# A change to a kernel

A Trainium2 kernel in Tile for eight cores. Each change is traced through the code before it is run; then its result is given, and at the end why.

## The inputs

From the reference program:

~~~python
D_MODEL = 1024
BATCH = 1
SEQ = 1024
DEPTH = 1
D_MIX = D_MODEL
MLA_HEADS = 4
MLA_NOPE = 128
MLA_ROPE = 64
MLA_QK = MLA_NOPE + MLA_ROPE
MLA_V = 128
MLA_Q_LORA = 384
MLA_KV_LORA = 256
DIFF_HEADS = 4
DIFF_DQK = 64
DIFF_DV = 2 * DIFF_DQK
IN_MLA = MLA_Q_LORA + MLA_KV_LORA + MLA_ROPE
IN_DIFF_Q = DIFF_HEADS * 2 * DIFF_DQK
IN_DIFF_V = DIFF_HEADS * DIFF_DV
IN_COLS = IN_MLA + 2 * IN_DIFF_Q + IN_DIFF_V
ROPE_THETA = 10000.0
Q_BLOCK = 128
RMS_EPS = 1e-6
PEER_HEADS = 8
PEER_NKEYS = 128
PEER_EXPERTS = PEER_NKEYS * PEER_NKEYS
PEER_DK_HALF = 128
PEER_TOPK = 16
PEER_CHUNK = 128
ADA_INIT = 0.2
kernel_name = "hybrid_mla_diffattn_peer_adaln"
_drawn_inputs = setup_float32
def setup_float32(seed: int = 0) -> dict:
    key = jax.random.key(0)
    keys = iter(jax.random.split(key, 40))
    def nrm(shape, scale):
        return jax.random.normal(next(keys), shape, jnp.float32) * scale
    def gain(shape):
        return 1.0 + nrm(shape, 0.02)
    L = DEPTH
    return {
        'x': nrm((BATCH, SEQ, D_MODEL), 1.0),
        'c': nrm((BATCH, D_MODEL), 1.0),
        'ada_w': nrm((L, D_MODEL, 6 * D_MODEL), ADA_INIT * D_MODEL ** -0.5),
        'ada_b': nrm((L, 6 * D_MODEL), 0.02),
        'norm1_g': gain((L, D_MODEL)),
        'w_in': nrm((L, D_MODEL, IN_COLS), D_MODEL ** -0.5),
        'mla_q_lat_g': gain((L, MLA_Q_LORA)),
        'mla_w_q_up': nrm((L, MLA_Q_LORA, MLA_HEADS * MLA_QK), MLA_Q_LORA ** -0.5),
        'mla_kv_lat_g': gain((L, MLA_KV_LORA)),
        'mla_w_kv_up': nrm((L, MLA_KV_LORA, MLA_HEADS * (MLA_NOPE + MLA_V)), MLA_KV_LORA ** -0.5),
        'mla_q_g': gain((L, MLA_QK)),
        'mla_k_g': gain((L, MLA_QK)),
        'diff_q_g': gain((L, DIFF_DQK)),
        'diff_k_g': gain((L, DIFF_DQK)),
        'diff_lq1': nrm((L, DIFF_DQK), 0.1),
        'diff_lk1': nrm((L, DIFF_DQK), 0.1),
        'diff_lq2': nrm((L, DIFF_DQK), 0.1),
        'diff_lk2': nrm((L, DIFF_DQK), 0.1),
        'diff_subln_g': gain((L, DIFF_DV)),
        'w_out': nrm((L, D_MIX, D_MODEL), D_MIX ** -0.5),
        'norm2_g': gain((L, D_MODEL)),
        'peer_w_q': nrm((L, D_MODEL, PEER_HEADS * 2 * PEER_DK_HALF), D_MODEL ** -0.5),
        'peer_sub_keys': nrm((L, PEER_HEADS, 2, PEER_NKEYS, PEER_DK_HALF), PEER_DK_HALF ** -0.5),
        'peer_u': nrm((L, PEER_EXPERTS, D_MODEL), D_MODEL ** -0.5),
        'peer_v': nrm((L, PEER_EXPERTS, D_MODEL), PEER_HEADS ** -0.5),
    }
def setup_float32(seed=0):
    import zlib
    import numpy as np
    out = dict(_drawn_inputs(seed))
    spreads = {}
    factors = {'ada_b': 3.459,
     'norm1_g': 8.0,
     'mla_q_lat_g': 8.0,
     'mla_w_q_up': 6.224,
     'mla_kv_lat_g': 8.0,
     'mla_w_kv_up': 3.774,
     'mla_q_g': 8.0,
     'mla_k_g': 8.0,
     'diff_q_g': 8.0,
     'diff_k_g': 8.0,
     'diff_lq1': 64.0,
     'diff_lk1': 8.0,
     'diff_lq2': 8.0,
     'diff_lk2': 4.58,
     'diff_subln_g': 59.139,
     'norm2_g': 8.0,
     'peer_u': 2.927}
    for name, (base, spread) in spreads.items():
        noise = np.random.default_rng([zlib.crc32(name.encode()), seed]).standard_normal(out[name].shape)
        drawn = base * np.exp(spread * noise) if base else spread * noise
        out[name] = __import__('jax').numpy.asarray(drawn.astype(out[name].dtype))
    for name, factor in factors.items():
        out[name] = (out[name] * factor).astype(out[name].dtype)
    return out
def setup_inputs():
    return {k: jnp.asarray(v).astype(jnp.bfloat16) for k, v in setup_float32(0).items()}
~~~

## The kernel

This version passes the check below. Parts that the changes do not touch are left out, as marked.

~~~python
import math
import numpy as np
from concourse import mybir
import concourse.bass as bass
from concourse.masks import make_identity
F32 = mybir.dt.float32
BF = mybir.dt.bfloat16
FH = mybir.dt.float16
I32 = mybir.dt.int32
ALU = mybir.AluOpType
AF = mybir.ActivationFunctionType
AX = mybir.AxisListType
ET = mybir.EngineType
G = [list(range(8))]
# ... lines 15 to 29 left out
def kernel(tc, ins, outs):
    nc = tc.nc
    V, S, PO, PE, SY = nc.vector, nc.scalar, nc.gpsimd, nc.tensor, nc.sync
# ... lines 33 to 35 left out
    def after(bi, other, how=SYNC):
        tc.add_manual_dep(bi.ins, other.ins.name, how, reason="order")
    chain = []
    def bulk(out, in_):
# ... lines 40 to 42 left out
        chain.append(bi)
    def exchange(dst, src, stream=None, **kw):
        with tc.collective(replica_groups=G, shared_outs=[dst], sems=1, stream=stream) as cc:
            inc = cc.remote_dma_broadcast_einops(dst, src, remote_sem=cc.sems[0], **kw)
            cc.wait_inc(cc.sems[0], inc, acquire=[dst])
    rope_d = nc.inline_tensor(rope_np(), name="rope_tab")
    with tc.sbuf_pool(name="per", bufs=1) as per, tc.psum_pool(name="psum", bufs=1) as pp:
        def big(shape, dt=F32):
            return pp.tile(shape, dt, name="big", tag="big", bufs=2)
        def us(shape, dt=F32):
            return pp.tile(shape, dt, name="us", tag="us", bufs=2)
        def sm(shape, dt=F32):
            return pp.tile(shape, dt, name="sm", tag="sm", bufs=2)
        idF = per.tile([128, 128], F32, name="idF")
        idB = per.tile([128, 128], BF, name="idB")
        idH = per.tile([128, 128], FH, name="idH")
# ... lines 59 to 71 left out
        iotaB = per.tile([128, 128], BF, name="iotaB")
        V.tensor_copy(iotaB[:], iotaI[:])
# ... lines 74 to 76 left out
        h2T = per.tile([128, 2, 8, 64], FH, name="h2T")
        modall = per.tile([128, 8, 6], F32, name="modall")
        prm = per.tile([128, 38], F32, name="prm")
        epsT = per.tile([128, 1], F32, name="epsT")
        V.memset(epsT[:], EPS)
        wA = per.tile([128, 8, 2240], BF, name="wA", tag="A")
        skT = per.tile([128, 16, 128], BF, name="skT")
# ... lines 84 to 89 stand in the diff
            crow = f1.tile([8, 128], BF, name="crow")
            SY.dma_start(out=crow[:], in_=ins["c"][0].rearrange("(b p) -> b p", p=128))
            ada = []
# ... lines 93 to 99 stand in the diff
            for nm, n in (("ada_b", 6), ("norm1_g", 8), ("norm2_g", 8), ("mla_q_lat_g", 3),
                          ("mla_kv_lat_g", 2), ("diff_subln_g", 1)):
                SY.dma_start(out=prow[off:off + n, :], in_=ins[nm][0].rearrange("(b p) -> b p", p=128))
                off += n
            SY.dma_start(out=prow[28:29, :], in_=ins["mla_q_g"][0:1, 0:128])
            SY.dma_start(out=prow[29:30, :], in_=ins["mla_k_g"][0:1, 0:128])
            xt = f1.tile([128, 1024], BF, name="xt")
            xo = fr.tile([128, 1024], BF, name="xo")
            pid = PO.partition_id()
            PO.dma_start(out=xt[:], in_=ins["x"][0, bass.ds(pid * 128, 128), :])
            rope = f1.tile([128, 64], F32, name="rope")
            PO.dma_start(out=rope[:], in_=rope_d[bass.ds(pid * 128, 128), :])
            gq = f1.tile([128, 4, 64], BF, name="gq")
            for i, src in enumerate((ins["diff_q_g"][0:1, :], ins["diff_k_g"][0:1, :],
                                     ins["mla_q_g"][0:1, 128:192], ins["mla_k_g"][0:1, 128:192])):
                PO.dma_start(out=gq[:, i, :], in_=src.to_broadcast([128, 64]))
            w_in_v = ins["w_in"][0].rearrange("(b p) n -> p b n", p=128)
            wqu = f1.tile([128, 3, 768], BF, name="wqu")
            wku = f1.tile([128, 2, 1024], BF, name="wku")
# ... lines 119 to 122 left out
            bulk(wqu[:], ins["mla_w_q_up"][0].rearrange("(b p) n -> p b n", p=128))
            bulk(wku[:], ins["mla_w_kv_up"][0].rearrange("(b p) n -> p b n", p=128))
            for i in range(4):
                bulk(wA[:, :, 1216 + 256 * i:1472 + 256 * i], w_in_v[:, :, 1216 + 256 * i:1472 + 256 * i])
            lq = f1.tile([128, 4, 64], BF, name="lq")
            for i, nm in enumerate(("diff_lq1", "diff_lk1", "diff_lq2", "diff_lk2")):
                PO.dma_start(out=lq[:, i, :], in_=ins[nm][0:1, :].to_broadcast([128, 64]))
# ... lines 130 to 136 stand in the diff
            PE.transpose(psc[:], crow[:], idB[0:8, 0:8])
            silu = f1.tile([128, 8], FH, name="silu")
            S.activation(silu[:], psc[:], AF.Silu)
            psm = sm([128, 6])
            for b in range(6):
                for k in range(8):
                    PE.matmul(psm[:, b:b + 1], lhsT=ada[b // 2][:, k, (b % 2) * 128:(b % 2) * 128 + 128], rhs=silu[:, k:k + 1],
                              start=(k == 0), stop=(k == 7))
            ps = sm([128, 30], BF)
            PE.transpose(ps[:], prow[:], idB[0:30, 0:30])
            V.tensor_copy(prm[:, 0:30], ps[:])
            adab, n1g, n2g = prm[:, 0:6], prm[:, 6:14], prm[:, 14:22]
            modm = fr.tile([128, 6], F32, name="modm")
            V.tensor_add(modm[:], psm[:], adab)
            exchange(modall[:], modm[:], repeat="R p f -> S p R f")
            mod = modall[:].rearrange("p r f -> p (r f)")
# ... lines 153 to 160 stand in the diff
            def rsqrt_newton(y, x, t):
                V.tensor_scalar(out=x, in0=x, scalar1=EPS, scalar2=None, op0=ALU.add)
                V.tensor_scalar(out=t.bitcast(I32), in0=x.bitcast(I32), scalar1=1, scalar2=None,
                                op0=ALU.logical_shift_right)
                V.tensor_scalar(out=y.bitcast(I32), in0=t.bitcast(I32), scalar1=-1.0, scalar2=float(0x5F3759DF),
                                op0=ALU.mult, op1=ALU.add)
                for _ in range(2):
# ... lines 168 to 170 left out
            xh = f1.tile([128, 1024], FH, name="xh")
# ... lines 172 to 174 left out
            psx = [sm([128, 4, 128], FH) for _ in range(2)]
            for b in range(8):
                PE.transpose(psx[b // 4][:, b % 4, :], xh[:, b * 128:(b + 1) * 128], idH[:])
            a1 = f1.tile([128, 8], F32, name="a1")
            V.scalar_tensor_tensor(out=a1[:], in0=sc1, scalar=1.0, in1=n1g, op0=ALU.add, op1=ALU.mult)
            hT = f1.tile([128, 8, 128], FH, name="hT")
# ... lines 181 to 185 left out
            lamt = f1.tile([128, 8], F32, name="lamt")
            jk = f1.tile([128, 704], BF, name="jk")
# ... lines 188 to 192 left out
            nlam = fr.tile([128, 1], F32, name="nlam")
            V.tensor_scalar(out=nlam[:], in0=lamt[:, 4:5], scalar1=-1.0, scalar2=-0.2, op0=ALU.mult, op1=ALU.add)
            Cg = f1.tile([128, 4, 64], F32, name="Cg")
            Sg = f1.tile([128, 4, 64], F32, name="Sg")
            gs = f1.tile([128, 4, 64], F32, name="gs")
# ... lines 198 to 200 left out
            cosb = rope[:, 0:32].unsqueeze(1).to_broadcast([128, 4, 32])
            sinb = rope[:, 32:64].unsqueeze(1).to_broadcast([128, 4, 32])
# ... lines 203 to 207 left out
            qkg = f1.tile([128, 1], F32, name="qkg")
# ... lines 209 to 211 left out
            snd = f1.tile([128, 8, SL], FH, name="snd")
# ... lines 213 to 216 left out
            PO.memset(snd[:, 0:4, 642:643], 1.0)
            V.tensor_scalar(out=snd[:, 4:8, 642:643], in0=prm[:, 27:28].unsqueeze(1).to_broadcast([128, 4, 1]),
                            scalar1=0.8, scalar2=None, op0=ALU.mult)
            def proj(dst, lo, hi):
                for k in range(8):
                    PE.matmul(dst, lhsT=hT[:, k, :], rhs=wA[:, k, lo:hi], start=(k == 0), stop=(k == 7))
            ropeo = f1.tile([128, 5, 64], FH, name="ropeo")
# ... lines 224 to 231 stand in the diff
                sa = Sg[:, ci:ci + 1, 0:32].to_broadcast([128, n, 32])
                sb = Sg[:, ci:ci + 1, 32:64].to_broadcast([128, n, 32])
                eng.tensor_mul(m1v, xin, cb)
                eng.tensor_mul(m2v[:, :, 0:32], xin[:, :, 32:64], sa)
                eng.tensor_mul(m2v[:, :, 32:64], xin[:, :, 0:32], sb)
                eng.tensor_add(out, m1v, m2v)
# ... lines 238 to 241 left out
            def diff_norm(w, pD, eng):
                sd = f1.tile([128, 512], F32, name="sd", tag="sd", bufs=2)
# ... lines 244 to 248 left out
                xd = f1.tile([128, 512], F32, name="xd", tag="sd", bufs=2)
                xdv = xd[:].rearrange("p (h d) -> p h d", h=8)
                V.tensor_tensor(out=xdv, in0=pDv, in1=st[:, a + 16:a + 24].unsqueeze(2).to_broadcast([128, 8, 64]),
                                op=ALU.mult)
                do_rope(dqk[:, 8 * w:8 * w + 8, :], xdv, 8, w, eng)
            def tr4(src4, s0, idx, scale=None, eng=None):
                p_ = sm([128, 4, 128], FH)
                for h in range(4):
                    PE.transpose(p_[:, h, :], src4[h], idH[:])
                dst = snd[:, s0:s0 + 4, idx * 128:(idx + 1) * 128]
                if scale is not None:
                    V.tensor_scalar(out=dst, in0=p_[:], scalar1=scale, scalar2=None, op0=ALU.mult)
                elif eng is S:
                    S.copy(dst, p_[:])
                else:
                    V.tensor_copy(dst, p_[:])
            xT = fr.tile([128, 8, 128], BF, name="xT")
# ... lines 266 to 272 stand in the diff
                if e // 2 not in ut:
                    load_u(e // 2)
                t = ut[e // 2]
                pu = us([128, 8, 128], BF)
                for b in range(8):
                    PE.transpose(pu[:, b, :], t[:, e % 2, b * 128:(b + 1) * 128], idB[:])
                if eng is V:
                    V.tensor_copy(uT[:, :, e, :], pu[:])
                else:
                    S.copy(uT[:, :, e, :], pu[:])
            def fill_x():
                pxt = us([128, 8, 128], BF)
                for b in range(8):
                    PE.transpose(pxt[:, b, :], xo[:, b * 128:(b + 1) * 128], idB[:])
                S.copy(xT[:], pxt[:])
            def fill_sk(g_):
                pk = us([128, 8, 128], BF)
# ... lines 290 to 296 stand in the diff
                pA = big([128, 1024])
                proj(pA[:, 0:384], 0, 384)
                proj(pA[:, 512:832], 384, 704)
                pD0 = diff_proj(0)
                S.activation(jk[:, 0:384], pA[:, 0:384], AF.Square, scale=384.0 ** -0.5, accum_out=st[:, 2:3])
                S.activation(jk[:, 384:640], pA[:, 512:768], AF.Square, scale=1.0 / 16.0, accum_out=st[:, 3:4])
                S.activation(jk[:, 640:704], pA[:, 768:832], AF.Square, scale=1.0 / 8.0, accum_out=st[:, 4:5])
                rsqrt_pool(st[:, 5:8], st[:, 2:5])
                lat = f1.tile([128, 640], FH, name="lat")
                V.tensor_scalar(out=lat[:, 0:384], in0=pA[:, 0:384], scalar1=st[:, 5:6], scalar2=None, op0=ALU.mult)
                S.mul(lat[:, 384:640], pA[:, 512:768], st[:, 6:7])
                psl = sm([128, 5, 128], FH)
                for b in range(5):
                    PE.transpose(psl[:, b, :], lat[:, b * 128:(b + 1) * 128], idH[:])
                latT = f1.tile([128, 5, 128], FH, name="latT")
# ... lines 312 to 314 left out
                pQ = big([128, 1024])
                for lo, hi in ((0, 512), (512, 768)):
                    for k in range(3):
                        PE.matmul(pQ[:, lo:hi], lhsT=latT[:, k, :], rhs=wqu[:, k, lo:hi], start=(k == 0), stop=(k == 2))
                V.tensor_scalar(out=pe[:, 4, :], in0=pA[:, 768:832], scalar1=st[:, 7:8], scalar2=None, op0=ALU.mult)
                pK = big([128, 1024])
                for lo, hi in ((0, 512), (512, 1024)):
                    for k in range(2):
                        PE.matmul(pK[:, lo:hi], lhsT=latT[:, 3 + k, :], rhs=wku[:, k, lo:hi], start=(k == 0), stop=(k == 1))
# ... lines 324 to 336 stand in the diff
                pD1 = diff_proj(1)
                rsqrt_newton(st[:, 20:32], st[:, 8:20], tt[:, 8:20])
                V.tensor_tensor(out=pe[:, 0:4, :], in0=pQv[:, :, 128:192],
                                in1=st[:, 24:28].unsqueeze(2).to_broadcast([128, 4, 64]), op=ALU.mult)
                do_rope(ropeo[:, 0:4, :], pe[:, 0:4, :], 4, 2, PO)
                do_rope(ropeo[:, 4:5, :], pe[:, 4:5, :], 1, 3, PO)
                qn = f1.tile([128, 4, 128], FH, name="qn")
                V.tensor_tensor(out=qn[:], in0=pQv[:, :, 0:128],
                                in1=st[:, 20:24].unsqueeze(2).to_broadcast([128, 4, 128]), op=ALU.mult)
                kn = f1.tile([128, 4, 128], FH, name="kn")
                V.tensor_tensor(out=kn[:], in0=pKv[:, :, 0:128],
# ... lines 348 to 358 stand in the diff
                tr4([dqf[:, h, :] for h in range(4)], 4, 0, eng=S)
                pr_ = sm([64, 5, 128], FH)
                for h in range(5):
                    PE.transpose(pr_[:, h, :], ropeo[:, h, :], idH[:])
                V.tensor_copy(snd[0:64, 0:4, 384:512], pr_[:, 0:4, :])
# ... lines 364 to 377 stand in the diff
            wq = per.tile([128, 8, 2048], BF, name="wq", tag="A")
            wq_v = ins["peer_w_q"][0].rearrange("(b p) n -> p b n", p=128)
            flg = fr.tile([128, 8], F32, name="flg")
            V.tensor_copy(flg[:, 0:3], rcv[:, 0, 640:643])
            rowm, fdiff, gcol = flg[:, 0:1], flg[:, 1:2], flg[:, 2:3]
            V.tensor_mul(flg[:, 3:4], fdiff, nlam[:])
# ... lines 384 to 387 left out
            q0m = at.tile([128, 8, 128], FH, name="q0m")
            q1m = at.tile([128, 8, 128], FH, name="q1m")
            V.tensor_scalar(out=q0m[:], in0=rcv[:, :, 0:128], scalar1=rowm, scalar2=None, op0=ALU.mult)
            V.tensor_scalar(out=q1m[:], in0=rcv[:, :, 0:128], scalar1=flg[:, 5:6], scalar2=None, op0=ALU.mult)
            a2 = fr.tile([128, 8], F32, name="a2")
            V.scalar_tensor_tensor(out=a2[:], in0=sc2, scalar=1.0, in1=n2g, op0=ALU.add, op1=ALU.mult)
            last_exp = [None]
            mid = at.tile([128, 4, 16], F32, name="mid")
            def bd(ap, w=64):
                return ap.unsqueeze(2).to_broadcast([128, 8, w])
            class Tile_:
                pass
            def s1S(qi):
# ... lines 401 to 403 left out
                o_.sg = at.tile([128, 16], F32, name="sg", tag="sg", bufs=3)
                o_.St = []
                if n <= 512:
                    bt = big([128, 2, 512])
                    o_.St = [bt[:, w, 0:n] for w in range(2)]
                    o_.bt = bt
                else:
                    o_.St = [big([128, 1024])[:, 0:n] for w in range(2)]
                for w in range(2):
                    for c0 in range(0, nk, 4):
# ... lines 414 to 416 left out
                        if w == 0:
                            PE.matmul(o, lhsT=q0m[:, qi, :], rhs=rcv[:, c0:c1, 128:256], start=True, stop=False)
                            PE.matmul(o, lhsT=rcv[:, qi, 384:512], rhs=rcv[:, c0:c1, 512:640],
                                      start=False, stop=not last)
                        else:
                            PE.matmul(o, lhsT=q1m[:, qi, :], rhs=rcv[:, c0:c1, 128:256], start=True, stop=not last)
                        if last:
                            PE.matmul(o_.St[w][:, qi * 128:n], lhsT=idB[:], rhs=maskB[:], start=False, stop=True)
                return o_
            def s1M(o_, ws=(0, 1)):
                sa, n = o_.sg, o_.n
                if ws[0] == 0:
                    o_.P = at.tile([128, 2, 1024], BF, name="P", tag="P", bufs=2)
# ... lines 430 to 436 left out
            def s2a(o_):
# ... lines 438 to 441 left out
                dg = at.tile([128, 128], BF, name="dg", tag="dg", bufs=2)
                V.tensor_scalar(out=dg[:], in0=idB[:], scalar1=sa[:, 6:7], scalar2=None, op0=ALU.mult)
                o_.PT = at.tile([128, 8, 128], BF, name="PT", tag="PT", bufs=2)
                for c0 in range(0, nk, 4):
                    c1 = min(c0 + 4, nk)
                    pt = sm([128, 4, 128])
                    for kb in range(c0, c1):
                        PE.matmul(pt[:, kb - c0, :], lhsT=o_.P[:, 0, kb * 128:(kb + 1) * 128], rhs=idB[:],
                                  start=True, stop=False)
                        PE.matmul(pt[:, kb - c0, :], lhsT=o_.P[:, 1, kb * 128:(kb + 1) * 128], rhs=dg[:],
                                  start=False, stop=True)
                    S.copy(o_.PT[:, c0:c1, :], pt[:, 0:c1 - c0, :])
            def s2b(o_):
                sa, nk = o_.sg, o_.qi + 1
                po = sm([128, 128])
                for kb in range(nk):
                    PE.matmul(po[:], lhsT=o_.PT[:, kb, :], rhs=rcv[:, kb, 256:384].bitcast(BF),
                              start=(kb == 0), stop=(kb == nk - 1))
                of = at.tile([128, 128], F32, name="of", tag="of", bufs=2)
# ... lines 461 to 465 left out
                o_.ob = at.tile([128, 128], BF, name="ob", tag="ob", bufs=2)
                V.tensor_scalar(out=o_.ob[:], in0=of[:], scalar1=sa[:, 10:11], scalar2=None, op0=ALU.mult)
            def s2c(o_, snd2):
                pot = sm([128, 128], BF)
                PE.transpose(pot[:], o_.ob[:], idB[:])
# ... lines 471 to 473 left out
            def mix(snd2):
                mixT = at.tile([128, 8, 64], BF, name="mixT", tag="mixT", bufs=1)
# ... lines 476 to 478 left out
            def res1(h, mixT):
                pX = sm([128, 8, 64])
                for b in range(8):
                    for k in range(8):
                        PE.matmul(pX[:, b, :], lhsT=w_out[:, k, b * 128:(b + 1) * 128], rhs=mixT[:, k, :],
                                  start=(k == 0), stop=(k == 7))
                x2v = x2T[:, :, 64 * h:64 * h + 64]
                t1 = rs["t1"] = at.tile([128, 8, 64], F32, name="t1", tag="t1")
                V.tensor_tensor(out=t1[:], in0=pX[:], in1=bd(g1), op=ALU.mult)
                V.tensor_tensor(out=x2v, in0=t1[:], in1=xT[:, :, 64 * h:64 * h + 64], op=ALU.add)
                sqb = rs["sqb"] = at.tile([128, 8, 64], BF, name="sqb", tag="sqb")
                S.activation(sqb[:], x2v, AF.Square)
            def res2(h):
                x2v = x2T[:, :, 64 * h:64 * h + 64]
                sqb, t1 = rs["sqb"], rs["t1"]
                pss = sm([128, 64])
                for b in range(8):
                    PE.matmul(pss[:], lhsT=onesB[:], rhs=sqb[:, b, :], start=(b == 0), stop=(b == 7))
                nw = at.tile([128, 3, 64], F32, name="nw", tag="nw")
                V.tensor_copy(nw[:, 0, :], pss[:])
                rsqrt_newton(nw[:, 1, :], nw[:, 0, :], nw[:, 2, :])
                t2 = at.tile([128, 8, 64], F32, name="t2", tag="t2")
                V.tensor_tensor(out=t2[:], in0=x2v, in1=nw[:, 1:2, :].to_broadcast([128, 8, 64]), op=ALU.mult)
# ... lines 502 to 518 stand in the diff
                snB = at.tile([128, 8, 64], BF, name="snd2", tag="snd2", bufs=2)
                t3 = s1S(3)
                t2_ = s1S(2)
# ... lines 522 to 533 stand in the diff
                s2a(t1_)
                s1M(t0_)
                s2c(t2_, snA)
                s2b(t1_)
                s2a(t0_)
                s2c(t1_, snA)
                s2b(t0_)
                t7 = s1S(7)
# ... lines 542 to 548 stand in the diff
                t6 = s1S(6)
                s1M(t6, (0,))
                res2(0)
                s1M(t6, (1,))
                fill_u(12, S)
                s2b(t7)
                fill_u(13, V)
                s2a(t6)
                s2c(t7, snB)
                fill_u(14, S)
                t5 = s1S(5)
                s2b(t6)
                fill_u(15, V)
                s1M(t5)
                s2c(t6, snB)
                u_tile(0, 0, ID)
                s2a(t5)
                t4 = s1S(4)
                u_tile(0, 1, ID)
                s1M(t4)
                s2b(t5)
                u_tile(0, 2, ID)
                s2a(t4)
                s2c(t5, snB)
                u_tile(0, 3, ID)
                s2b(t4)
                u_tile(0, 4, ID)
                s2c(t4, snB)
                mB = mix(snB)
                u_tile(0, 5, ID)
# ... lines 579 to 582 left out
                u_tile(0, 6, AF.Gelu)
                res2(1)
                gelu_fix(4, 6)
        for h in range(8):
            bulk(wq[:, h, :], wq_v[:, h, :])
        at.release()
        fr.release()
        if True:
            lTs = []
            Grs = []
            bk = tc.alloc_tile_pool(name="back", bufs=1, side="right", reuse_waits="tile")
            keys = {}
            def tkA(h):
                qT = bk.tile([128, 16, 64], FH, name="qT", tag="qT", bufs=2)
                pq = big([128, 16, 64])
                for hp in range(16):
                    for k in range(8):
                        PE.matmul(pq[:, hp, :], lhsT=wq[:, k, hp * 128:(hp + 1) * 128], rhs=h2T[:, h, k, :],
                                  start=(k == 0), stop=(k == 7))
                S.copy(qT[:], pq[:])
                keys[h] = qT
            def tkB(h):
                qT = keys[h]
                v16 = bk.tile([128, 8, 16], F32, name="v16", tag="v16")
                pS = big([128, 8, 128])
                for hh in range(2):
                    for j in range(8):
                        hp = 8 * hh + j
                        PE.matmul(pS[64 * hh:64 * hh + 64, j, :], lhsT=qT[:, hp, :], rhs=skT[:, hp, :],
                                  start=True, stop=True)
                key = bk.tile([128, 8, 128], F32, name="key", tag="x2k")
# ... lines 614 to 624 stand in the diff
                V.tensor_scalar(out=ii[:, :, 0, :], in0=vi[:, :, 0, :], scalar1=127, scalar2=7,
                                op0=ALU.bitwise_and, op1=ALU.logical_shift_left)
                V.tensor_scalar(out=ii[:, :, 1, :], in0=vi[:, :, 1, :], scalar1=127, scalar2=None, op0=ALU.bitwise_and)
                cand = bk.tile([128, 4, 50], F32, name="cand", tag="cand")
                eid = bk.tile([128, 4, 50], I32, name="eid", tag="eid")
                o = 0
                for a0, a1_, nb in ((0, 1, 16), (1, 2, 8), (2, 3, 5), (3, 4, 4), (4, 5, 3), (5, 8, 2), (8, 16, 1)):
                    na = a1_ - a0
                    for t, d, op in ((vv, cand, ALU.add), (ii, eid, ALU.bitwise_or)):
                        if nb == 1:
                            V.tensor_tensor(out=d[:, :, o:o + na], in0=t[:, :, 0, a0:a1_],
                                            in1=t[:, :, 1, 0:1].to_broadcast([128, 4, na]), op=op)
                        else:
                            for i, a in enumerate(range(a0, a1_)):
                                V.tensor_tensor(out=d[:, :, o + nb * i:o + nb * i + nb],
                                                in0=t[:, :, 0, a:a + 1].to_broadcast([128, 4, nb]),
                                                in1=t[:, :, 1, 0:nb], op=op)
                    o += na * nb
                mx = bk.tile([128, 4], F32, name="mx", tag="mx")
                V.tensor_scalar(out=mx[:], in0=cand[:, :, 0], scalar1=2.0 ** -6, scalar2=None, op0=ALU.add)
                pk_ = bk.tile([128, 4, 50], F32, name="pk_", tag="pk_")
                V.tensor_tensor(out=cand[:], in0=cand[:], in1=mx[:].unsqueeze(2).to_broadcast([128, 4, 50]),
                                op=ALU.subtract)
# ... lines 648 to 658 stand in the diff
                                op1=ALU.logical_shift_right)
                V.tensor_scalar(out=tmpi[:, 1, :], in0=pki, scalar1=127, scalar2=None, op0=ALU.bitwise_and)
                V.tensor_scalar(out=tmpi[:, 2, :], in0=pki, scalar1=-16384, scalar2=None, op0=ALU.bitwise_and)
                lst = bk.tile([128, 3, 64], F32, name="lst", tag="lst")
                V.tensor_copy(lst[:, 0:2, :], tmpi[:, 0:2, :])
                keys[h] = (tmpi, lst)
            def tkB2(h):
                tmpi, lst = keys[h]
                pex = bk.tile([128, 4, 16], F32, name="pex", tag="pex")
                S.activation(pex[:], tmpi[:, 2, :].bitcast(F32).rearrange("p (h k) -> p h k", h=4), AF.Exp)
                zz = bk.tile([128, 8], F32, name="zz", tag="zz")
                V.tensor_reduce(out=zz[:, 0:4], in_=pex[:], axis=AX.X, op=ALU.add)
                V.reciprocal(zz[:, 4:8], zz[:, 0:4])
                V.tensor_tensor(out=lst[:, 2, :].rearrange("p (h k) -> p h k", h=4), in0=pex[:],
                                in1=zz[:, 4:8].unsqueeze(2).to_broadcast([128, 4, 16]), op=ALU.mult)
                keys[h] = lst
            def tkC(h):
                lst = keys[h]
                plt = sm([128, 3, 64])
                for i in range(3):
# ... lines 679 to 712 stand in the diff
            g2b = bk.tile([128, 8, 128], F32, name="g2b")
            g2f = g2b[:].rearrange("p b d -> p (b d)")
            def prep_out():
                pg2 = big([128, 8, 128])
                for b in range(8):
                    dgm = bk.tile([128, 128], F32, name="dgm", tag="dgm", bufs=2)
                    V.tensor_scalar(out=dgm[:], in0=idF[:], scalar1=g2[:, b:b + 1], scalar2=None, op0=ALU.mult)
                    PE.matmul(pg2[:, b, :], lhsT=onesF[:], rhs=dgm[:], start=True, stop=True)
                V.tensor_copy(g2b[:], pg2[:])
                x2p = big([128, 8, 128])
                for b in range(8):
                    PE.transpose(x2p[:, b, :], x2T[:, b, :], idF[:])
                x2k = cur["x2k"] = bk.tile([128, 1024], F32, name="x2k", tag="x2k")
                S.copy(x2k[:], x2p[:].rearrange("p b d -> p (b d)"))
            GE = AF.Gelu
            vS_ = []
            def load_v():
                vS = per.tile([128, 16, 1024], BF, name="vS", tag="A")
                v_v = ins["peer_v"][0].rearrange("(n p) d -> p n d", p=128)
                for i in range(8):
                    bulk(vS[:, 2 * i:2 * i + 2, :], v_v[:, 2 * i:2 * i + 2, :])
                vS_.append(vS)
            vt = {}
# ... lines 736 to 744 stand in the diff
                vt[p] = py, ys, yr
# ... lines 746 to 752 stand in the diff
                V.tensor_tensor(out=ys[:, hf * 512:(hf + 1) * 512], in0=py[:, hf * 512:(hf + 1) * 512],
                                in1=g2f[:, hf * 512:(hf + 1) * 512], op=ALU.mult)
            def vrs(p, c0, wid):
                _, ys, yr = vt[p]
                ysv, yrv = ys[:, c0:c0 + wid], yr[:, c0:c0 + wid]
                with tc.collective(replica_groups=G, shared_outs=[yrv], shared_ins=[ysv], sems=1, stream="rs") as cc:
# ... lines 759 to 761 left out
            def vfin(p, c0, wid):
                yr = vt[p][2]
                yrv = yr[:, c0:c0 + wid]
                if c0 == 0:
                    x2r = bk.tile([16, 1024], F32, name="x2r", tag="x2r", bufs=1)
                    oa = bk.tile([16, 8, 1024], BF, name="oa", tag="oa", bufs=1)
                    vt[p] += (x2r, oa)
                    SY.dma_start(out=x2r[:], in_=cur["x2k"][16 * p:16 * p + 16, :])
# ... lines 770 to 774 left out
                exchange(oav, yrv, stream="ag", repeat="R p f -> S p R f")
                SY.dma_start(out=out_v[p // 4, p % 4][:, :, c0:c0 + wid], in_=oav)
            with tc.manual_schedule(engines={ET.PE, ET.DVE, ET.Activation}):
                tkA(0)
                u_tile(0, 7, GE)
                tkB(0)
# ... lines 781 to 825 stand in the diff
                        if hf == 0 and p > 0:
                            vfin(p - 1, 0, 1024)
                    if p < 7:
                        vrs(p, 0, 1024)
                vfin(7, 0, 512)
                vfin(7, 512, 512)
        bk.release()
        mg.release()
        mu.release()
~~~

## The check

Each version is built for the chip and then run in the instruction-level simulator with its race detector on. The run must end, and the outputs must be finite and agree with the reference within bounds. A version can fail by a data race, a semaphore race, a deadlock, NaN or inf, wrong values, a read of memory that it has not written, or a refusal by the build. The simulator fills memory that was never written with NaN and refuses most reads of bytes that still belong to an earlier tile. Tile gives a tile its slot at its first write; tiles of one tag take their slots in the order in which the code first writes them, while other ready work may be reordered; a deadlock over slots is found when the kernel is built.

## Change 1, to the kernel above

~~~diff
--- before.py
+++ after.py
@@ -84,6 +84,7 @@
         h2x = [per.tile([128, 8, 512], FH, name=f"h2x{i}") for i in range(2)]
         mu = tc.alloc_tile_pool(name="mu", bufs=1, side="left")
         uT = mu.tile([128, 8, 16, 128], BF, name="uT")
+        mg = tc.alloc_tile_pool(name="mg", bufs=1, side="left")
         fr = tc.alloc_tile_pool(name="front", bufs=1, side="right")
         f1 = tc.alloc_tile_pool(name="front1", bufs=1, side="left")
         if True:
@@ -93,7 +94,7 @@
             ada_v = ins["ada_w"][0].rearrange("(b p) n -> p b n", p=128)
             prow = f1.tile([30, 128], BF, name="prow")
             for h in range(3):
-                a_ = fr.tile([128, 8, 256], BF, name="ada", tag="ust", bufs=3)
+                a_ = mg.tile([128, 8, 256], BF, name="ada", tag="ust", bufs=8)
                 SY.dma_start(out=a_[:], in_=ada_v[:, :, 256 * h:256 * h + 256])
                 ada.append(a_)
             off = 0
@@ -130,7 +131,6 @@
             for i in range(2):
                 PO.dma_start(out=xo[64 * i:64 * i + 64, :], in_=ins["x"][0, bass.ds(pid * 64 + 512 * i, 64), :])
             u_v = ins["peer_u"][0].rearrange("(n p) d -> p n d", p=128)
-            w_out = fr.tile([128, 8, 1024], BF, name="w_out")
             w_out_v = ins["w_out"][0].rearrange("(b p) n -> p b n", p=128)
             sk_rows = fr.tile([128, 16, 128], BF, name="sk_rows")
             psc = sm([128, 8], BF)
@@ -153,8 +153,9 @@
             sh1, sc1, g1, sh2, sc2, g2 = [mod[:, 8 * i:8 * i + 8] for i in range(6)]
             st = f1.tile([128, 64], F32, name="st")
             tt = f1.tile([128, 64], F32, name="tt")
-            def f4(shape=(128, 1024), dt=F32):
-                return f1.tile(list(shape), dt, name="f4", tag="f4", bufs=2)
+            def f4(w, tag):
+                shape, dt = [128, w], F32
+                return f1.tile(list(shape), dt, name="f4", tag=tag, bufs=1)
             def rsqrt_pool(y, x):
                 PO.tensor_scalar(out=x, in0=x, scalar1=EPS, scalar2=None, op0=ALU.add)
                 PO.tensor_tensor(out=y, in0=x, in1=mhalf[:, 0:x.shape[-1]], op=ALU.pow)
@@ -224,8 +225,8 @@
             dqk = f1.tile([128, 16, 64], FH, name="dqk")
             pe = f1.tile([128, 5, 64], F32, name="pe")
             def do_rope(out, xin, n, ci, eng):
-                m1 = f1.tile([128, 512], F32, name="rm", tag="rm", bufs=3)
-                m2 = f1.tile([128, 512], F32, name="rm", tag="rm", bufs=3)
+                m1 = f1.tile([128, 512], F32, name="rm", tag="rm", bufs=4)
+                m2 = f1.tile([128, 512], F32, name="rm", tag="rm", bufs=4)
                 m1v = m1[:, 0:n * 64].rearrange("p (h d) -> p h d", h=n)
                 m2v = m2[:, 0:n * 64].rearrange("p (h d) -> p h d", h=n)
                 cb = Cg[:, ci:ci + 1, :].to_broadcast([128, n, 64])
@@ -266,7 +267,7 @@
             skv_ = skT[:].rearrange("p s (a k) -> p k s a", k=16)
             ut = {}
             def load_u(i):
-                t = fr.tile([128, 2, 1024], BF, name="ust", tag="ust", bufs=3)
+                t = mg.tile([128, 2, 1024], BF, name="ust", tag="ust", bufs=8)
                 bulk(t[:], u_v[:, 2 * i:2 * i + 2, :])
                 ut[i] = t
             def fill_u(e, eng):
@@ -290,7 +291,7 @@
                 for b in range(8):
                     PE.transpose(pk[:, b, :], sk_rows[:, 8 * g_ + b, :], idB[:])
                 V.tensor_copy(skv_[:, 8 * g_:8 * g_ + 8, :, :], pk[:].rearrange("p k (s a) -> p k s a", s=16))
-            for i in range(3):
+            for i in range(8):
                 load_u(i)
             rcv = fr.tile([128, 8, SL], FH, name="rcv")
             with tc.manual_schedule(engines={ET.PE}):
@@ -324,13 +325,13 @@
                 pQv = pQ[:, 0:768].rearrange("p (h d) -> p h d", h=4)
                 pKv = pK[:].rearrange("p (h d) -> p h d", h=4)
                 diff_norm(0, pD0, PO)
-                sq = f4()
+                sq = f4(768, "f4q")
                 sqv = sq[:, 0:768].rearrange("p (h d) -> p h d", h=4)
                 S.activation(sq[:, 0:768], pQ[:, 0:768], AF.Square, scale=128.0 ** -0.5)
                 V.tensor_reduce(out=st[:, 8:12], in_=sqv[:, :, 0:128], axis=AX.X, op=ALU.add)
                 V.tensor_reduce(out=st[:, 12:16], in_=sqv[:, :, 128:192], axis=AX.X, op=ALU.add)
                 V.tensor_scalar(out=st[:, 12:16], in0=st[:, 12:16], scalar1=2.0, scalar2=None, op0=ALU.mult)
-                sk_ = f4()
+                sk_ = f4(512, "f4k")
                 skv = sk_[:, 0:512].rearrange("p (h d) -> p h d", h=4)
                 S.activation(skv, pKv[:, :, 0:128], AF.Square, scale=128.0 ** -0.5)
                 V.tensor_reduce(out=st[:, 16:20], in_=skv, axis=AX.X, op=ALU.add)
@@ -348,11 +349,9 @@
                                 in1=st[:, 28:32].unsqueeze(2).to_broadcast([128, 4, 128]), op=ALU.mult)
                 S.copy(snd[:, 0:4, 256:384].bitcast(BF), pKv[:, :, 128:256])
                 diff_norm(1, pD1, V)
-                pV = big([128, 512])
+                pV = sm([128, 512])
                 proj(pV[:], 1728, 2240)
                 S.copy(snd[:, 4:8, 256:384].bitcast(BF), pV[:].rearrange("p (h d) -> p h d", h=4))
-                for e in range(4):
-                    fill_u(e, S)
                 tr4([qn[:, h, :] for h in range(4)], 0, 0, scale=qkg[:, 0:1])
                 tr4([kn[:, h, :] for h in range(4)], 0, 1, eng=S)
                 dqf = dqk[:].rearrange("p (h s) d -> p h (s d)", s=2)
@@ -364,14 +363,14 @@
                 S.copy(snd[0:64, 0:4, 512:640], pr_[:, 4:5, :].to_broadcast([64, 4, 128]))
                 tr4([dqf[:, 4 + h, :] for h in range(4)], 4, 1)
                 exchange(rcv[:], snd[:], rearrange="R p S f -> S p R f")
-                for e in range(4, 8):
+                for e in range(7):
                     fill_u(e, V if e % 2 else S)
                 fill_x()
         f1.release()
-        mg = tc.alloc_tile_pool(name="mg", bufs=1, side="left", reuse_waits="tile")
-        ga = mg.tile([128, 16, 8, 8, 16], BF, name="ga")
+        gaT = [mg.tile([128, 2, 8, 8, 16], BF, name="ga", tag="ust", bufs=8) for _ in range(8)]
         at = tc.alloc_tile_pool(name="attn", bufs=1, side="right", reuse_waits="tile")
         if True:
+            w_out = at.tile([128, 8, 1024], BF, name="w_out")
             for i in range(4):
                 bulk(w_out[:, 2 * i:2 * i + 2, :], w_out_v[:, 2 * i:2 * i + 2, :])
             bulk(sk_rows[:], ins["peer_sub_keys"][0].rearrange("h s (a k) d -> (h s a) k d", k=16))
@@ -502,17 +501,17 @@
                 V.tensor_tensor(out=t1[:], in0=t2[:], in1=bd(a2[:]), op=ALU.mult)
                 V.tensor_tensor(out=h2T[:, h], in0=t1[:], in1=bd(sh2), op=ALU.add)
                 exchange(h2x[h][:], h2T[:, h].rearrange("p b t -> p (b t)"), repeat="R p f -> S p R f")
-            gar = ga[:].rearrange("q e p r t -> q e r p t")
             def u_tile(hf, e, fn):
                 h2v = h2x[hf][:].rearrange("p r (b t) -> p r b t", b=8)
                 pu = us([128, 512])
                 for k in range(8):
                     PE.matmul(pu[:], lhsT=uT[:, k, e, :], rhs=h2v[:, :, k, :], start=(k == 0), stop=(k == 7))
                 src = pu[:].rearrange("q (r p t) -> q r p t", r=8, p=4)
-                S.activation(gar[:, e, :, 4 * hf:4 * hf + 4, :], src, fn)
+                S.activation(gaT[e // 2][:, e % 2, 4 * hf:4 * hf + 4, :, :].rearrange("q p r t -> q r p t"), src, fn)
             def gelu_fix(e0, e1):
-                gv = ga[:, e0:e1, 0:4, :, :].rearrange("q e p r t -> q e (p r t)")
-                S.activation(gv, gv, AF.Gelu)
+                for i in range(e0 // 2, e1 // 2):
+                    gv = gaT[i][:, :, 0:4, :, :].rearrange("q e p r t -> q e (p r t)")
+                    S.activation(gv, gv, AF.Gelu)
             ID = AF.Identity
             with tc.manual_schedule(engines={ET.PE, ET.DVE, ET.Activation}):
                 snA = at.tile([128, 8, 64], BF, name="snd2", tag="snd2", bufs=2)
@@ -522,12 +521,12 @@
                 s1M(t3)
                 s2a(t3)
                 s1M(t2_)
-                fill_u(8, V)
+                fill_u(7, V)
                 t1_ = s1S(1)
                 s2b(t3)
                 s2a(t2_)
                 s1M(t1_)
-                fill_u(9, S)
+                fill_u(8, S)
                 t0_ = s1S(0)
                 s2c(t3, snA)
                 s2b(t2_)
@@ -542,7 +541,8 @@
                 s2c(t0_, snA)
                 mA = mix(snA)
                 s1M(t7)
-                fill_u(10, S)
+                fill_u(9, S)
+                fill_u(10, V)
                 fill_u(11, S)
                 s2a(t7)
                 res1(0, mA)
@@ -614,11 +614,14 @@
                 V.scalar_tensor_tensor(out=key[:].bitcast(I32), in0=pS[:].bitcast(I32),
                                        scalar=-128, in1=iotaI[:].unsqueeze(1).to_broadcast([128, 8, 128]),
                                        op0=ALU.bitwise_and, op1=ALU.bitwise_or)
-                for j in range(8):
-                    kt = bk.tile([128, 128], F32, name="kt", tag="kt", bufs=2)
-                    V.max(v16[:, j, 0:8], key[:, j, :])
-                    V.match_replace(kt[:], v16[:, j, 0:8], key[:, j, :], -3.0e38)
-                    V.max(v16[:, j, 8:16], kt[:])
+                for j in range(0, 8, 2):
+                    kt = bk.tile([128, 2, 128], F32, name="kt", tag="kt")
+                    for i in range(2):
+                        V.max(v16[:, j + i, 0:8], key[:, j + i, :])
+                    for i in range(2):
+                        V.match_replace(kt[:, i, :], v16[:, j + i, 0:8], key[:, j + i, :], -3.0e38)
+                    for i in range(2):
+                        V.max(v16[:, j + i, 8:16], kt[:, i, :])
                 vv = v16[:].rearrange("p (h s) k -> p h s k", s=2)
                 ii = bk.tile([128, 4, 2, 16], I32, name="ii", tag="ii")
                 vi = vv.bitcast(I32)
@@ -648,11 +651,13 @@
                 V.scalar_tensor_tensor(out=pk_[:].bitcast(I32), in0=cand[:].bitcast(I32), scalar=-16384, in1=eid[:],
                                        op0=ALU.bitwise_and, op1=ALU.bitwise_or)
                 pick = bk.tile([128, 4, 16], F32, name="pick", tag="pick")
+                kt = bk.tile([128, 4, 50], F32, name="kt2", tag="kt2")
                 for h_ in range(4):
-                    kt = bk.tile([128, 50], F32, name="kt2", tag="kt2", bufs=2)
                     V.max(pick[:, h_, 0:8], pk_[:, h_, :])
-                    V.match_replace(kt[:], pick[:, h_, 0:8], pk_[:, h_, :], -3.0e38)
-                    V.max(pick[:, h_, 8:16], kt[:])
+                for h_ in range(4):
+                    V.match_replace(kt[:, h_, :], pick[:, h_, 0:8], pk_[:, h_, :], -3.0e38)
+                for h_ in range(4):
+                    V.max(pick[:, h_, 8:16], kt[:, h_, :])
                 pki = pick[:].rearrange("p h k -> p (h k)").bitcast(I32)
                 tmpi = bk.tile([128, 3, 64], I32, name="tmpi", tag="tmpi")
                 V.tensor_scalar(out=tmpi[:, 0, :], in0=pki, scalar1=16383, scalar2=7, op0=ALU.bitwise_and,
@@ -679,34 +684,36 @@
                     for hh in range(2):
                         r_ = slice(64 * hh, 64 * hh + 64)
                         PE.transpose(plt[r_, i, :], lst[r_, i, :], idF[r_, r_])
-                lT = bk.tile([128, 3, 64], F32, name="lT", tag="lT", bufs=2)
+                lT = bk.tile([128, 3, 64], BF, name="lT", tag="lT", bufs=2)
                 V.tensor_copy(lT[:], plt[:])
                 lTs.append(lT)
             Grs = []
             cur = {}
+            iotaT = bk.tile([128, 128, 8], BF, name="iotaT")
+            V.tensor_copy(iotaT[:], iotaB[:].unsqueeze(2).to_broadcast([128, 128, 8]))
             def gD(h, g):
                 lT = lTs[h]
-                cur[h, g] = []
-                for q in range(4):
-                    t = 4 * g + q
-                    Ah = bk.tile([128, 128], BF, name="Ah", tag="Ah", bufs=12)
-                    Bh = bk.tile([128, 128], BF, name="Bh", tag="Bh", bufs=12)
-                    V.tensor_scalar(out=Bh[:], in0=iotaB[:], scalar1=lT[:, 1, t:t + 1], scalar2=None,
-                                    op0=ALU.is_equal)
-                    V.tensor_scalar(out=Ah[:], in0=iotaB[:], scalar1=lT[:, 0, t:t + 1], scalar2=lT[:, 2, t:t + 1],
-                                    op0=ALU.is_equal, op1=ALU.mult)
-                    cur[h, g].append((Ah, Bh))
+                Ah = bk.tile([128, 128, 8], BF, name="Ah", tag="Ah", bufs=2)
+                Bh = bk.tile([128, 128, 8], BF, name="Bh", tag="Bh", bufs=2)
+                def row(i):
+                    return lT[:, i:i + 1, 8 * g:8 * g + 8].to_broadcast([128, 128, 8])
+                V.tensor_tensor(out=Ah[:], in0=iotaT[:], in1=row(0), op=ALU.is_equal)
+                V.tensor_tensor(out=Bh[:], in0=iotaT[:], in1=row(1), op=ALU.is_equal)
+                V.tensor_tensor(out=Ah[:], in0=Ah[:], in1=row(2), op=ALU.mult)
+                cur[h, g] = Ah, Bh
             def gP(h, g):
-                t4 = g % 4
-                if t4 == 0:
+                if g % 2 == 0:
                     cur["Gs"] = bk.tile([128, 8, 16, 16], BF, name="Gs", tag="Gs", bufs=2)
                 Gs = cur["Gs"]
                 Gsv = Gs[:].rearrange("p s i t -> p t (s i)")
-                pg = sm([128, 4, 128])
-                for q, (Ah, Bh) in enumerate(cur.pop((h, g))):
-                    PE.matmul(pg[:, q, :], lhsT=Bh[:], rhs=Ah[:], start=True, stop=True)
-                S.copy(Gsv[:, 4 * t4:4 * t4 + 4, :], pg[:])
-                if t4 == 3:
+                Ah, Bh = cur.pop((h, g))
+                for c in range(2):
+                    pg = sm([128, 4, 128])
+                    for q in range(4):
+                        PE.matmul(pg[:, q, :], lhsT=Bh[:, :, 4 * c + q], rhs=Ah[:, :, 4 * c + q], start=True, stop=True)
+                    o = 8 * (g % 2) + 4 * c
+                    S.copy(Gsv[:, o:o + 4, :], pg[:])
+                if g % 2 == 1:
                     Gr = bk.tile([128, 8, 256], BF, name="Gr", tag="Gr", bufs=4)
                     exchange(Gr[:], Gs[:].rearrange("p s i t -> p s (i t)"), stream="g", rearrange="R p S f -> S p R f")
                     Grs.append(Gr)
@@ -736,9 +743,9 @@
             out_v = outs[0][0].rearrange("(h r p q) d -> h p q r d", h=2, r=8, p=4)
             def vpre(p):
                 Gv = Grs[p][:].rearrange("p r (e t) -> p e r t", e=16)
-                for hf in range(2):
-                    gap = ga[:, 8 * hf:8 * hf + 8, p, :, :]
-                    V.tensor_tensor(out=gap, in0=gap, in1=Gv[:, 8 * hf:8 * hf + 8, :, :], op=ALU.mult)
+                for i in range(8):
+                    gap = gaT[i][:, :, p, :, :]
+                    V.tensor_tensor(out=gap, in0=gap, in1=Gv[:, 2 * i:2 * i + 2, :, :], op=ALU.mult)
                 py = big([128, 1024])
                 ys = bk.tile([128, 1024], BF, name="ys", tag="ys", bufs=2)
                 yr = bk.tile([16, 1024], BF, name="yr", tag="yr", bufs=2)
@@ -746,7 +753,7 @@
             def vmm(p, hf, e0, e1):
                 py = vt[p][0]
                 for e in range(e0, e1):
-                    PE.matmul(py[:, hf * 512:(hf + 1) * 512], lhsT=ga[:, e, p, :, :],
+                    PE.matmul(py[:, hf * 512:(hf + 1) * 512], lhsT=gaT[e // 2][:, e % 2, p, :, :],
                               rhs=vS_[0][:, e, hf * 512:(hf + 1) * 512], start=(e == 0), stop=(e == 15))
             def vys(p, hf):
                 py, ys, _ = vt[p]
@@ -781,45 +788,47 @@
                 u_tile(0, 8, GE)
                 tkA(1)
                 load_v()
-                for e in range(9, 13):
+                for e in range(9, 12):
                     u_tile(0, e, GE)
                 tkB2(0)
+                u_tile(0, 12, GE)
+                tkC(0)
+                gD(0, 0)
                 u_tile(0, 13, GE)
-                tkC(0)
-                u_tile(0, 14, GE)
-                gD(0, 0)
-                gD(0, 1)
-                u_tile(0, 15, GE)
-                for g in range(16):
+                for g in range(8):
                     gP(0, g)
-                    if g % 2 == 0:
-                        u_tile(1, g // 2, GE)
-                    if g + 2 < 16:
-                        gD(0, g + 2)
-                u_tile(1, 8, GE)
+                    if g < 7:
+                        gD(0, g + 1)
+                    k = 14 + g
+                    u_tile(k // 16, k % 16, GE)
                 tkB(1)
-                for e in range(9, 14):
+                for e in range(6, 11):
                     u_tile(1, e, GE)
                 tkB2(1)
-                u_tile(1, 14, GE)
                 prep_out()
-                u_tile(1, 15, GE)
+                u_tile(1, 11, GE)
                 tkC(1)
+                gD(1, 0)
+                u_tile(1, 12, GE)
+                for g in range(3):
+                    gP(1, g)
+                    gD(1, g + 1)
+                    u_tile(1, 13 + g, GE)
                 vpre(0)
-                gD(1, 0)
-                gD(1, 1)
-                gn = 0
+                gn = 3
                 for p in range(8):
+                    if p < 4 and p < 7:
+                        vpre(p + 1)
                     for hf in range(2):
-                        for e0 in (0, 4, 8, 12):
-                            if e0 == 12 and hf == 1 and p < 7:
-                                vpre(p + 1)
-                            vmm(p, hf, e0, e0 + 4)
-                            if gn < 16 and (p or hf or e0 >= 4):
-                                gP(1, gn)
-                                gn += 1
-                                if gn + 1 < 16:
-                                    gD(1, gn + 1)
+                        vmm(p, hf, 0, 8)
+                        if gn < 8 and (p or hf):
+                            gP(1, gn)
+                            gn += 1
+                            if gn < 8:
+                                gD(1, gn)
+                        if hf == 0 and 4 <= p < 7:
+                            vpre(p + 1)
+                        vmm(p, hf, 8, 16)
                         vys(p, hf)
                         if p == 7:
                             vrs(p, 512 * hf, 512)
~~~

### Trace

1. Hunks, in order.
 - `mg` is created early on the left, between `mu` and `f1`.
 - `ada` tiles move from `fr` to `mg`, tag `ust`, 8 buffers.
 - `w_out` leaves `fr`.
 - `f4` takes a width and a tag.
 - `rm` goes from 3 to 4 buffers.
 - `load_u` allocates in `mg`, and eight loads are issued up front.
 - `sq` and `sk_` get their own tags.
 - `pV` moves from PSUM `big` to `sm`, and four `fill_u` calls go.
 - The later loop fills e = 0..6. `ga` becomes eight `gaT` tiles on `ust`. `w_out` is allocated in `at`.
 - `u_tile` and `gelu_fix` address `gaT`. The calls `fill_u(7..11)` are shifted.
 - `kt` and `kt2` are batched.
 - `lT` becomes bf16, `iotaT` is new, and `gD`/`gP` work on 8 tokens.
 - `vpre` and `vmm` use `gaT`. The last schedule is rewritten.

2. Pool stack. Left holds `mu`, `mg`, `f1`; `f1.release()` takes the top. Right holds `fr`, `at`, later `bk`. The final releases are `bk`, `mg`, `mu`. The order nests.

3. Tag `ust`. Bytes per partition: `ada` 8*256*2 = 4096, `ust` 2*1024*2 = 4096, `gaT` 2*8*8*16*2 = 4096. The first writes are ada 0..2 (slots 0..2), u 0..4 (slots 3..7), then u 5..7, which wait for the ada slots. Those free after the `psm` matmuls, which need only `crow`, `silu` and the ada loads, all earlier. Does a `gaT` tile ever wait on a fill that comes later? `gaT[0]` is first written in `u_tile(0, 0, ID)`, after `fill_u(15, V)`; all eight u tiles have had their last reader in program order by then. The next first writes come at e = 2, 4, ..., 14. No cycle.

4. Fills. Calls are e = 0..6, then 7, 8, 9, 10, 11, 12, 13, 14, 15: sixteen, each once. `ut` holds 0..7, so `if e // 2 not in ut` never loads again. `uT` is complete before `u_tile(0, 0, ID)`.

5. Addresses of `gaT`. Old `ga` was [e, p, r, t]; new `[:, e % 2, 4 * hf:4 * hf + 4, :, :]` is [q, 4, 8, 16], rearranged to q r p t, and `src` is r=8, p=4, t=16: 512 elements, equal shapes. `gelu_fix(4, 6)` gives i = 2 only, whose two e rows were written by `u_tile(0, 4, ID)` and `u_tile(0, 5, ID)`. Other calls may stand in lines 579 to 582, left out. `vmm` takes [128, 8, 16], 128 columns. `vpre` pairs [128, 2, 8, 16] with `Gv[:, 2 * i:2 * i + 2, :, :]` of the same shape.

6. Front space. `mg` +32768; `ada`/`ust` -12288; `w_out` -16384; `f4` 8192 to 3072 + 2048, so -3072; `rm` +2048. Net +3072. The named tiles sum as follows.
 - `per` is about 65.7 KB, chiefly `wA` 35840, `h2x` 16384, `skT` 4096, with `x2T`, the iotas and the constants taken at likely sizes.
 - `mu` + `mg` is 65536.
 - `fr`: `xo` 2048, `xT` 2048, `sk_rows` 4096, `rcv` about 10304, small ones 128, making 18624.
 - `f1`: `snd` 10304, `rm` 8192, `f4` 5120, `wqu` 4608, `wku` 4096, `sd` 4096, and the rest about 21500, making 57920.
 The total is about 207744 of about 212,800 (the Trainium skill, SBUF, gives about 208 KiB usable). It fits by some 5 KB, but declarations left out keep it from being exact. The attention phase shrinks: `ust` -12288, with `w_out` only changing pools.

7. Is `f4` called elsewhere with no arguments? Both printed calls carry `(768, "f4q")` and `(512, "f4k")`, and their slices `0:768`, `0:512` fit. Omitted lines are not printed.

8. `pV` in `sm`: 512 fp32 is 2048 bytes, one bank. `big` takes 4 banks, `us` 2, `sm` 2: eight. Its reader is `S.copy(snd[:, 4:8, 256:384]...)`; the following `tr4` calls take the next `sm` slots in order and wait for that copy where they reuse the slot. No circular need: the copy requires only the projection.

9. `w_out` in `at`. Its writers are the four `bulk` calls directly after the allocation; its reader is `res1`. It may lie on old `f1` bytes; the pool is allocated with `reuse_waits="tile"` after `f1.release()`, so the loads wait for those readers, all earlier in the code.

10. Batched top-16. For a pair j, two `V.max` calls write `v16[:, j + i, 0:8]`, two replaces write `kt[:, i, :]`, two maxes read it. With one buffer, the next pair's replace waits for the prior max, earlier on the same engine. `kt2` [128, 4, 50] has every row written before it is read. Same values as before.

11. `gD`. `lT` is [128, 3, 64]; `row(i)` is [128, 1, 8] broadcast to [128, 128, 8]. Does bf16 harm the comparison? Indices run 0..127, exact in bf16. The weight was formerly rounded when `Ah` was written as bf16, and now it is rounded in `lT` and multiplied by exactly 0 or 1: same result. The in-place multiply has equal input and output patterns, and `tensor_tensor` has no 2-port mode (Trainium skill, VectorE), so the half-split overlap hazard does not arise. Tile orders the read after the write.

12. `gP`. For g = 0: c = 0 gives o = 0, c = 1 gives o = 4; for g = 1: o = 8 and 12. Sixteen tokens, then the exchange. `lhsT=Bh[:, :, 4 * c + q]` is 128 columns at step 8, a free-dimension step, a legal operand. Four matmuls with `start=True` share a bank but write disjoint columns once each; the Trainium skill, PSUM, says a first matmul clears bits and not data.

13. Rings in `gD`/`gP`. `Ah`/`Bh` have 2 slots; `gD(0, 2)` reuses the slot of `gD(0, 0)`, read by `gP(0, 0)`, issued earlier. `gD(1, 0)` reuses the slot read by `gP(0, 6)`. Clean.

14. `Gr`, 4 buffers: is there a cycle? Tiles 0..3 come from h = 0. `gP(1, 1)` sends tile 4, which needs the slot of tile 0, whose last reader is `vpre(0)`, printed after the loop `for g in range(3)`. The old code had `vpre(0)` first. The work between, on the three engines held in order, is `gD(1, 2)`, `u_tile(1, 14, GE)`, `gP(1, 2)`, `gD(1, 3)`, `u_tile(1, 15, GE)`. `gP(1, 2)` writes `Gs` number 5, whose slot was `Gs` 3, freed by exchange 3, not 4. None of these reads Gr 4, and the exchange itself is not on a manually ordered compute engine, so it waits while `vpre(0)` runs. `vpre(0)` needs Gr 0 and `gaT` only. The wait ends.

15. Later trips. p = 0: `vpre(1)`, then at hf = 1 `gP(1, 3)` sends Gr 5 into the slot of Gr 1, already read. p = 1: `vpre(2)`, `gP(1, 4)`, `gP(1, 5)` sends Gr 6. `gP(1, 4)` needs the `Gs` slot of exchange 4, open since `vpre(0)`. p = 2: `vpre(3)`, `gP(1, 6)`, `gP(1, 7)` sends Gr 7. p = 3: `vpre(4)` reads Gr 4, already appended. p = 4..6 call `vpre(5..7)` between the halves. gn ends at 8 and every `gD` runs once.

16. Coverage of `u_tile`: (0, 7..13), then k = 14..21 gives (0, 14), (0, 15), (1, 0..5); then (1, 6..10), 11, 12, and 13..15. All precede `vpre(0)`. `py` is first written by `vmm`, so calling `vpre(p + 1)` early takes no PSUM bank.

17. `prep_out` before `tkC(1)`: `x2k` shares a tag with `key`, whose readers in `tkB(1)` come earlier. `iotaT` is written before the last block from `iotaB`. Back space: `iotaT` +2048, `Ah`/`Bh` 6144 to 8192, `lT` -768, `kt2` +400; small, in a phase without `fr` and `at`.

18. Weighing. No fault follows from the printed lines. The riskiest new access is exchange 4 into Gr's first slot, traced before `vpre(0)`; it is closed because `Gs = cur["Gs"]` in `gP(1, 2)` is the other buffer and nothing before `vpre(0)` needs Gr 4. Front space is the next risk, growing 3072 bytes with some 5 KB estimated free. The forecast is a pass.

Verdict before the run: it passes the check (chance of passing: 77 in 100).

### Result

The version was refused by the build.

~~~text
ValueError: Not enough space for pool "back" with 82.9375 kb per partition, max_allocated=0 in MemoryType.SB. There was 79.6875 kb per partition left
Pool allocated at kernel.py:658
~~~

## Trying a fix

The message says pool "back" asks for 82.9375 kb per partition, 84928 bytes, where 79.6875 kb, 81600 bytes, are left: 3328 too many. The printed `bk` tiles, rounded to 32 bytes, sum to exactly 84928. The change added 2048 for `iotaT`, 2048 net for the wider `Ah` and `Bh`, 400 for `kt2`, and took 768 from `lT`: net 3728. The old pool's 81200 fitted with 400 to spare. Step 17 listed these growths but never set them against the space left. A repair must free at least 3328 bytes. `qT` holds two buffers of 2048, yet `tkB(0)`, its first tile's last reader, precedes `tkA(1)`, which writes the second. Halving one `qT` buffer's length would not suffice, nor would dropping one buffer alone (2048), so `dgm` and `kt` need trimming too, or `Gs`, `ys` or `yr`.

~~~diff
--- before.py
+++ after.py
@@ -594,5 +594,5 @@
             keys = {}
             def tkA(h):
-                qT = bk.tile([128, 16, 64], FH, name="qT", tag="qT", bufs=2)
+                qT = bk.tile([128, 16, 64], FH, name="qT", tag="qT", bufs=1)
                 pq = big([128, 16, 64])
                 for hp in range(16):
@@ -749,5 +749,5 @@
                 py = big([128, 1024])
                 ys = bk.tile([128, 1024], BF, name="ys", tag="ys", bufs=2)
-                yr = bk.tile([16, 1024], BF, name="yr", tag="yr", bufs=2)
+                yr = bk.tile([16, 1024], BF, name="yr", tag="yr", bufs=1)
                 vt[p] = py, ys, yr
             def vmm(p, hf, e0, e1):
~~~

Each edit frees 2048 bytes, 4096 in all, so "back" asks for 80832 of 81600 bytes. `tkA(1)` waits for the matmuls of `tkB(0)`, issued earlier. The risk is `yr`: its second tile waits for the reader in `vfin` of the earlier trip, and `vfin(p - 1, 0, 1024)` stands before `vrs(p, 0, 1024)` in the code, so no cycle is expected. The fault on Gr's first slot traced in step 14 remains a smaller risk. Chance of passing: 74 in 100.

The patched version was refused by the build.

~~~text
(Matmult: I-1864)Source Kernel "test_kernel:timed_kernel"File "kernel.py",line 686 [INTERNAL_ERROR] [NCC_IBIR151] PSUM partition on transpose matrix multiplication outputs must be 0, got partition 64 instead! - Please open a support ticket at https:/issues/new. You may also be able to obtain more information using the 'XLA_IR_DEBUG' and 'XLA_HLO_DEBUG' environment variables.
~~~

### A second try, on top of the first

The space fault is gone: pool "back" no longer stands in the message, so a fault it hid shows. The first cause's closing remarks on `dgm` and `kt` were needless. Its order was also wrong for p = 7, where `vrs(7, 0, 512)` precedes `vfin(6, 0, 1024)`; no slot deadlock was reported. NCC_IBIR151 now refuses a transposing matmul whose PSUM output starts at partition 64. Counting from the hunk headers, line 686 is `PE.transpose(plt[r_, i, :], ...)`; for `hh` = 1, `r_` is 64 to 127. The change left that line alone, and the message does not show why it is refused only now. No other printed transpose has an output starting above partition 0. A repair can move the data without transpose mode: an ordinary matmul against `idF[:, r_]` yields the same block, placed as the `pS` matmuls are.

~~~diff
--- before.py
+++ after.py
@@ -684,5 +684,5 @@
                     for hh in range(2):
                         r_ = slice(64 * hh, 64 * hh + 64)
-                        PE.transpose(plt[r_, i, :], lst[r_, i, :], idF[r_, r_])
+                        PE.matmul(plt[r_, i, :], lhsT=lst[:, i, :], rhs=idF[:, r_], start=True, stop=True)
                 lT = bk.tile([128, 3, 64], BF, name="lT", tag="lT", bufs=2)
                 V.tensor_copy(lT[:], plt[:])
~~~

For each half the sum over 128 rows picks row 64 * hh + t of `lst`, so `plt` holds what the transpose gave. All rows of `lst` are written and finite, and indices up to 127 survive the float32 product. Outputs are disjoint and never accumulated, so cleared bits do no harm. The risks are a further refusal behind this one, since the reason for its late appearance is unknown, and the single `yr` buffer at p = 7. Chance of passing: 70 in 100.

The patched version passed the check.

The run confirms both builds' refusals are cured; nothing ran on a chip. It does not explain why the unchanged transposes passed before. With one `yr` buffer, `vrs(7, 0, 512)` must wait for the reads in `vfin(6, 0, 1024)`, which stands later in the code. "400 to spare" contradicts its 32-byte rounding: two `kt2` tiles took 448, so net growth was 3680, with 352 spare. "The fault on Gr's first slot" is false: step 14 found none.

## Why change 1 failed

The space rule comes from the message: a pool must fit in what the other open pools leave, here `per`, `mu` and `mg`. `mg` holds 32,768 bytes before and after, so the room did not grow; only a slack of 352 bytes protected the earlier pool. The two halved rings free 4,096 bytes, leaving 768.

The second rule is the build's own, as its message words it for these transposes: the output must start at PSUM partition 0. The patched version passes once those transposes are ordinary matmuls, which bears out that they were what was refused. The kernel before the change passed with the same transposes, so the runs do not show what made the rule apply. The matmul form gives the same block: `idF[:, r_]` selects one row of `lst` for each output column, and the other half adds zeros. Both cures change the program built; neither loosens a check.

On a chip. The build refuses this version, so no program exists and nothing reaches a chip.

The trace in hindsight. Step 17 went wrong. It closed its list of growths with "small, in a phase without `fr` and `at`", assuming that the freed pools left slack. `back` takes their place and was never summed; step 6 summed only the front phase.

Step 6's own figures, set against a sum of the printed `bk` tiles, sufficed: about 65,700 for `per` plus 65,536 for `mu` and `mg` leaves about 81,600 of about 212,800, less than `back` wants.

Step 18 repeated the error with "No fault follows from the printed lines" and named exchange 4 and the front space as the leading risks. The patched version, which leaves the front lines and the order of exchange 4 alone, passes. The refusal of the transposes could not be foreseen from the printed lines, since the change leaves them as they were.

To carry over. When a change adds or enlarges tiles in several pools, sum every phase's open pools in bytes, including a late pool that replaces released ones. A net growth of 3.6 KiB is not small until the slack of that phase has been computed.
